# A change to a kernel

A Trainium2 kernel in raw Bass. Each change is traced through the code before it is run; then its result is given, and at the end why.

## The inputs

From the reference program:

~~~python
D_MODEL = 1024
BATCH = 1
SEQ = 256
DEPTH = 2
N_EVEN = (DEPTH + 1) // 2
N_ODD = DEPTH // 2
A_WIDTH = D_MODEL // 2
A_HEADS = 4
A_HEAD_DIM = A_WIDTH // A_HEADS
MLSTM_CHUNK = 128
CONV_WIDTH = 5
B_WIDTH = D_MODEL - A_WIDTH
B_GROUPS = 4
B_GROUP_DIM = B_WIDTH // B_GROUPS
SGU_CHUNK = 128
AB_IN = 4 * A_WIDTH + 4 * A_HEADS + 2 * B_WIDTH
C_HEADS = 16
C_NOPE = 64
C_ROPE = 32
C_V = 64
Q_LORA = 384
KV_LORA = 256
C_IN = Q_LORA + KV_LORA + C_ROPE
ROPE_BASE = 10000.0
Q_BLOCK = 128
D_FF = 4 * D_MODEL
EPS = 1e-6
DEPTH_2 = 1
N_HEADS = 16
HEAD_DIM = D_MODEL // N_HEADS
N_MIXERS = 2
CHUNK = 64
LEFT_CHUNKS = 8
BAND = (LEFT_CHUNKS + 1) * CHUNK
REL_CLIP = 128
N_REL = (CHUNK - 1) + REL_CLIP + 1
D_FF_2 = int(math.ceil(D_MODEL * 8 / 3 / 256) * 256)
N_A_LAYERS = (DEPTH_2 + N_MIXERS - 1) // N_MIXERS
RMS_EPS = 1e-6
_drawn_inputs = setup_inputs
def setup_inputs(seed=0):
    out = dict(first_inputs(seed))
    for name, value in second_inputs(seed + 1).items():
        if name != "x":
            out[name + "_2"] = value
    return out
def setup_inputs(seed=0):
    import zlib
    import numpy as np
    out = dict(_drawn_inputs(seed))
    spreads = {}
    factors = {'ab_norm': 2.903,
     'ab_head_g': 7.141,
     'ab_v_g': 7.022,
     'ab_bs': 7.614,
     'c_norm': 8.0,
     'c_q_g': 8.0,
     'c_kv_g': 8.0,
     'g_pre_mix_2': 3.263,
     'g_post_mix_2': 3.514,
     'g_pre_ffn_2': 3.67,
     'g_post_ffn_2': 4.847}
    for name, (base, spread) in spreads.items():
        noise = np.random.default_rng([zlib.crc32(name.encode()), seed]).standard_normal(out[name].shape)
        drawn = base * np.exp(spread * noise) if base else spread * noise
        out[name] = __import__('jax').numpy.asarray(drawn.astype(out[name].dtype))
    for name, factor in factors.items():
        out[name] = (out[name] * factor).astype(out[name].dtype)
    return out
~~~

## The kernel

This version passes the check below. Parts that the changes do not touch are left out, as marked.

~~~python
import math
from contextlib import ExitStack
import concourse.bass as bass
import numpy as np
from concourse import mybir
F32 = mybir.dt.float32
F32R = mybir.dt.float32r
I32 = mybir.dt.int32
ALU = mybir.AluOpType
ACT = mybir.ActivationFunctionType
AX = mybir.AxisListType
P = 128
D = 1024
KB = D // P
S = 256
TB = S // P
PIECE = 2048
RING = 3
EPS = 1e-6
NEG = -1.0e30
A_W, A_H, A_D, TAPS = 512, 4, 128, 5
PAD = (TAPS - 1) // 2
B_W, B_G = 512, 4
C_H, C_NOPE, C_ROPE, C_V = 16, 64, 32, 64
C_QK = C_NOPE + C_ROPE
# ... lines 26 to 30 left out
FC = D_FF // CH
H2, HD2, CHUNK = 16, 64, 64
# ... lines 33 to 38 stand in the diff
P_FFN0 = 16
P_CIN = P_FFN0 + 2 * FC
# ... lines 41 to 44 left out
P_V2 = P_FFN1 + 2 * FC
P_QK2 = P_V2 + 4
P_O2 = P_QK2 + 8
P_GLU = P_O2 + 4
PIECES = P_GLU + 3 * GC
QK_ORDER = (0, 2, 1, 3)
T_AB, T_AMIX, T_FFN0, T_C, T_LAT, T_CMIX, T_FFN1, T_2, T_2MIX, T_GLU = range(10)
# ... lines 52 to 74 left out
PAIRS = {t: (2, 3, 0, 1) if t == T_AMIX else tuple(range(T_BANKS[t])) for t in range(len(T_BANKS))}
# ... lines 76 to 81 left out
def build(nc, d, out):
    ctx = ExitStack()
    with ctx:
        def sb(name, shape, dt=F32):
            return ctx.enter_context(nc.sbuf_tensor(name, shape, dt))
        def sem(name):
            return ctx.enter_context(nc.semaphore(name))
# ... lines 89 to 99 left out
        g_hi = sb("g_hi", [P, 3, 2 * S], F32R)
        g_lo = sb("g_lo", [P, 3, 2 * S], F32R)
        ident = sb("ident", [P, P])
# ... lines 103 to 108 left out
        r_row = sb("r_row", [P, S])
# ... lines 110 to 127 left out
        arena = sb("arena", [P, ARENA])
# ... lines 129 to 141 left out
        ca = Carve()
# ... lines 143 to 150 left out
        hsum = ca(TB, A_W)
        decay = [g_act[:, :, :].rearrange("p u c -> p (u c)").rearrange("p (h c) -> p h c", h=A_H), ca(A_H, 3 * P)]
        score = g_mul[:, 0:2, :].rearrange("p u (b t) -> p u b t", b=4)
        ws_raw = g_act[:, 2, :].rearrange("p (g t) -> p g t", g=B_G)
# ... lines 155 to 177 stand in the diff
        qfT = cc(C_H, S)
# ... lines 179 to 209 left out
        piece_used = sem("piece_used")
# ... lines 211 to 215 left out
        ab_small = sem("ab_small")
# ... lines 217 to 227 left out
        dve_step = sem("dve_step")
        act_step = sem("act_step")
        vecs_turned = sem("vecs_turned")
# ... lines 231 to 236 stand in the diff
        x_ready = sem("x_ready")
# ... lines 238 to 241 left out
        acc_part = sem("acc_part")
# ... lines 243 to 250 stand in the diff
        evac_qk = sem("evac_qk")
# ... lines 252 to 257 left out
        row_ready = sem("row_ready")
# ... lines 259 to 265 left out
        m_stored = sem("m_stored")
        m_spread = [sem(f"m_spread{back}") for back in range(2)]
# ... lines 268 to 356 left out
        def bank(b, n=1):
            return psum[:, b:b + n, :].rearrange("p b c -> p (b c)")
# ... lines 359 to 392 left out
        def _(sp):
# ... lines 394 to 425 left out
            for tb in range(TB):
                sp.dma_start(x[:, tb, :], x_v[:, tb, :]).then_inc(x_loaded[tb], 16)
            halves = raw[:, 0, :].rearrange("p (k c) -> p k c", k=KB)
            sp.dma_start(halves[:, 0:KB // 2, :], SRC[P_QK][:, 0:KB // 2, :]).then_inc(first_half, 16)
# ... lines 430 to 436 stand in the diff
                    load_vec(sp, name).then_inc(vecs_loaded, 16)
            for n in range(RING, RING + 3):
                load_static(n)
            sp.dma_start(vg_row, d["ab_v_g"][0].partition_broadcast(P)).then_inc(vg_loaded, 16)
            sp.dma_start(pos_i[:, :], d["positions"][0].rearrange("(t p) -> p t", p=P),
                         allow_slow_non_contiguous=True).then_inc(pos_loaded, 16)
            sp.dma_start(rel_t[:, :], d["rel_bias_2"][0]).then_inc(rel_loaded, 16)
# ... lines 444 to 453 left out
            for tb in range(TB):
                for half in range(2):
                    cs = slice(half * 512, (half + 1) * 512)
                    sp.wait_ge(x_ready, X_AT["out"] + 2 * tb + half + 1)
                    sp.dma_start(out_v[:, tb, cs], x[:, tb, cs]).then_inc(x_stored, 16)
            sp.wait_ge(x_stored, 16 * 2 * TB)
        @block.gpsimd
        def _(pool):
            steps = [0]
            def step(ins):
                steps[0] += 1
                ins.then_inc(pool_step, 1)
                pool.wait_ge(pool_step, steps[0])
            pool.memset(ones[:, :], 1.0).then_inc(ones_ready, 1)
            step(pool.memset(ident[:, :], 0.0))
            pool.affine_select(out=ident[:, :], in_=ident[:, :], compare_op=ALU.not_equal, fill=1.0, base=0,
# ... lines 470 to 475 stand in the diff
                    pool.wait_ge(ss_act, SS_ACT.index(name) + 1)
# ... lines 477 to 487 left out
            def conv(j):
                pool.wait_ge(taps_ready, j + 1)
                dst = qk_conv[:, 2 * QK_ORDER[j] + 1, :]
                for t in range(1, TAPS):
                    ins = pool.tensor_tensor(dst, dst, taps[:, j % 2, (t - 1) * S:t * S], ALU.add)
# ... lines 493 to 510 stand in the diff
                    own = decay[back][:, :, b * P:(b + 1) * P]
                    ins = pool.affine_select(out=own, in_=own, compare_op=ALU.is_ge, fill=-NEG, base=0,
# ... lines 513 to 518 stand in the diff
            groups = vb[:, :, :].rearrange("p t (g c) -> p (t g) c", g=B_G)
# ... lines 520 to 531 left out
            pool.tensor_copy(kfT[C_NOPE:C_QK, 0:C_H, :],
                             krT[C_NOPE:C_QK, :].unsqueeze(1).to_broadcast([C_ROPE, C_H, S])).then_inc(kfT_rope, 1)
# ... lines 534 to 548 left out
        def _(act):
            steps = [0]
            def step(ins):
                steps[0] += 1
                ins.then_inc(act_step, 1)
                act.wait_ge(act_step, steps[0])
            def hi(n):
                if n >= PIECES:
                    return
                act.wait_ge(arrived[n % RING], 16 * (n // RING + 1))
                if n >= RING:
                    act.wait_ge(piece_used, n - RING + 1)
                for dst, src in zip(views(n, w_hi, False), views(n, raw, True)):
                    ins = act.activation(dst, src, ACT.Copy)
                ins.then_inc(hi_ready, 1)
            def hi_quarter(n, c):
                if c == 0:
                    act.wait_ge(arrived[n % RING], 16 * (n // RING + 1))
                    act.wait_ge(piece_used, n - RING + 1)
                cs = slice(c * PIECE // 4, (c + 1) * PIECE // 4)
                ins = act.activation(w_hi[:, n % RING, cs], raw[:, n % RING, cs], ACT.Copy)
                if c == 3:
                    ins.then_inc(hi_ready, 1)
# ... lines 572 to 576 left out
            def turn(t, *part_of):
                part_of = part_of or (None,)
                for at, q in list(enumerate(PAIRS[t]))[slice(*part_of)]:
                    act.wait_ge(turned, turned_base(t) + at + 1)
                    if t == T_FFN0 and q == PAIRS[T_AMIX][3]:
                        act.wait_ge(piece_used, P_AOUT + 4)
                    for k in range(2 * q, min(2 * q + 2, T_BLOCKS[t])):
                        g = gain(t, k)
                        ins = act.activation(h_hi[:, k, :], bank(4 + q)[:, (k % 2) * S:(k % 2 + 1) * S], ACT.Copy,
                                             scale=1.0 if g is None else g)
                    ins.then_inc(h_hi_ready, 1)
# ... lines 588 to 601 left out
            def row_out(n, b):
                act.wait_ge(row_spread, n + 1)
                act.activation(r_row[:, :], bank(b)[:, 0:S], ACT.Copy).then_inc(row_ready, 1)
            def rs(name, i=0):
                c = JOBS[name][0] + i
                return rstd[:, c:c + 1]
            load_vec(act, "ab_norm").then_inc(norm_loaded, 16)
            act.dma_start(gw_raw[:, :, :], w_in[:, :, 4 * A_W:4 * A_W + 16]).then_inc(gw_loaded, 16)
            act.wait_ge(vecs_turned, 1)
            act.activation(cols[:, 0:KB], bank(0)[:, 0:KB], ACT.Copy).then_inc(cols_ready, 1)
            act.wait_ge(cols_ready, 1)
            for c in range(2):
                turn(T_AB, 2 * c, 2 * c + 2)
                act.wait_ge((first_half, arrived[0])[c], 16)
# ... lines 616 to 634 stand in the diff
                b0 = 2 * QK_ORDER[j]
                act.activation(qkT[:, b0:b0 + 2, :], qk_conv[:, b0:b0 + 2, :], ACT.Silu)\
                    .then_inc(silu_done, 1)
# ... lines 638 to 647 left out
            for j in range(1, 4):
                hi(P_QK + j + RING)
                conv_taps(j - 1)
            act.wait_ge(rstd_ready, JOB_AT["ab1"] + 1)
# ... lines 652 to 657 stand in the diff
                               scale=rs(f"ab{tb}"))\
# ... lines 659 to 665 stand in the diff
            def decay_of(u):
# ... lines 667 to 681 stand in the diff
                act.activation(vb[:, tb, :], bank(tb), ACT.Gelu_apprx_tanh, scale=rs(f"ab{tb}"))\
                    .then_inc(evac_vb, 1)
            hi(P_VB + 1 + RING)
            hi(P_U + RING)
            act.wait_ge(piece_used, P_U + 2)
# ... lines 687 to 692 left out
            act.wait_ge(piece_used, P_OA + 2)
            for tb in range(TB):
                act.activation(oa[:, tb, :], bank(tb), ACT.Sigmoid, scale=rs(f"ab{tb}")).then_inc(evac_oa, 1)
# ... lines 696 to 745 left out
            for j in range(3):
                act.wait_ge(piece_used, P_UQ + j + 1)
                for tb in range(TB):
                    ins = act.activation(q_tok[:, tb, j * 512:(j + 1) * 512], bank(2 * j + tb), ACT.Copy,
                                         scale=float(C_QK) ** -0.5)
# ... lines 751 to 777 left out
            def copy_pc(h):
# ... lines 779 to 781 left out
                act.activation(probT_of(h), bank(2 + h % 2), ACT.Copy).then_inc(at_ptsb[0], 1)
# ... lines 783 to 795 left out
            turn(T_2)
            hi(P_V2 + RING - 1)
# ... lines 798 to 805 stand in the diff
                    act.activation(v2[:, tb, n * 512:(n + 1) * 512], bank(2 * n + tb), ACT.Copy,
                                   scale=r_both[:, tb:tb + 1]).then_inc(evac_v2, 1)
                hi(P_V2 + 2 * n + 1 + RING)
                if n == 0:
                    hi(P_V2 + 2 + RING)
            def copy_pt(h):
# ... lines 812 to 814 left out
                act.activation(probT_of(h)[:, 0:3 * P], bank(4 + h % 2)[:, 0:3 * P], ACT.Copy).then_inc(at_ptsb[1], 1)
            def exp2(h):
# ... lines 817 to 819 left out
                for qb, (c0, c1) in enumerate(((0, P), (P, 3 * P))):
                    ins = act.activation(prob2[:, h % 4, c0:c1], s2[:, h % 2, c0:c1], ACT.Exp, scale=-1.0,
                                         bias=nmax2[:, qb, h:h + 1], accum_out=psm2[:, qb, h:h + 1])
# ... lines 823 to 834 left out
            for p in range(6, H2 // 2 + 1):
                for h in (2 * p, 2 * p + 1):
                    if h < H2:
# ... lines 838 to 847 stand in the diff
                    act.wait_ge(acc_part, ACC_AT[stage] + 1)
                else:
                    act.wait_ge(piece_used, last + 1)
# ... lines 851 to 862 left out
            def glu_hi(c, r):
                act.wait_ge(mul_out, hb + c + 1)
                act.activation(g_hi[:, r, :], g_mul[:, r, :], ACT.Copy).then_inc(g_hi_ready, 1)
# ... lines 866 to 889 left out
        def _(dve):
            steps = [0]
            def step(ins):
                steps[0] += 1
                ins.then_inc(dve_step, 1)
                dve.wait_ge(dve_step, steps[0])
            def lo(n):
                if n >= PIECES:
                    return
                dve.wait_ge(hi_ready, n + 1)
                for dst, src, high in zip(views(n, w_lo, False), views(n, raw, True), views(n, w_hi, False)):
                    ins = dve.tensor_tensor(dst, src, high, ALU.subtract)
                ins.then_inc(lo_ready, 1)
# ... lines 903 to 915 left out
            def turn(t, *part_of):
                part_of = part_of or (None,)
                for at, q in list(enumerate(PAIRS[t]))[slice(*part_of)]:
                    dve.wait_ge(h_hi_ready, t_base(t) + at + 1)
                    for k in range(2 * q, min(2 * q + 2, T_BLOCKS[t])):
                        g = gain(t, k)
                        ins = dve.scalar_tensor_tensor(
                            out=h_lo[:, k, :], in0=bank(4 + q)[:, (k % 2) * S:(k % 2 + 1) * S],
                            scalar=1.0 if g is None else g, in1=h_hi[:, k, :], op0=ALU.mult, op1=ALU.subtract)
                    ins.then_inc(h_lo_ready, 1)
            def rs(name, i=0):
                c = JOBS[name][0] + i
                return rstd[:, c:c + 1]
            def rs_wait(name):
                dve.wait_ge(rstd_ready, JOB_AT[name] + 1)
            def residual(stage, last, tb, half, jobs=None):
# ... lines 932 to 935 left out
                else:
                    dve.wait_ge(acc_part, ACC_AT[stage] + 2 * half + tb + 1)
                xh = x[:, tb, half * 512:(half + 1) * 512]
                dve.scalar_tensor_tensor(out=xh, in0=bank(2 * tb + half), scalar=rs(jobs[tb]) if jobs else 1.0,
                                         in1=xh, op0=ALU.mult, op1=ALU.add).then_inc(x_ready, 1)
# ... lines 941 to 952 left out
            def diagonal(cols_of_r):
                for tb in range(TB):
                    dve.tensor_scalar(diag[:, tb, :], ident[:, :], cols_of_r[tb], None, ALU.mult)\
                        .then_inc(diag_ready, 1)
# ... lines 957 to 963 stand in the diff
                cs = slice(c * PIECE // 2, (c + 1) * PIECE // 2)
                dve.wait_ge((hi_half, hi_ready)[c], 1)
# ... lines 966 to 995 stand in the diff
                dve.tensor_tensor(qk_pad[:, b0:b0 + 2, PAD:PAD + S],
                                  bank(QK_ORDER[j]).rearrange("p (b t) -> p b t", b=2),
                                  r_row[:, :].unsqueeze(1).to_broadcast([P, 2, S]), ALU.mult).then_inc(evac_qk, 1)
                dve.wait_ge(evac_qk, j + 1)
            def conv(j):
                b = 2 * QK_ORDER[j]
                for t in range(TAPS):
                    dst, src, w = qk_conv[:, b, :], qk_pad[:, b, t:t + S], col("ab_conv", 8 * t + b)
                    if t == 0:
                        ins = dve.tensor_scalar(dst, src, w, None, ALU.mult)
                    else:
                        ins = dve.scalar_tensor_tensor(out=dst, in0=src, scalar=w, in1=dst,
                                                       op0=ALU.mult, op1=ALU.add)
                    if t < TAPS - 1:
                        step(ins)
# ... lines 1011 to 1031 stand in the diff
            qk_out(3)
# ... lines 1033 to 1040 stand in the diff
                dve.wait_ge(s_ready, h + 1)
                src = bank(2 + h % 2)
                w = decay[back][:, h, :]
# ... lines 1044 to 1047 left out
                ins.then_inc(g_ready, 1)
            def unit_out(u):
# ... lines 1050 to 1056 stand in the diff
                step(dve.reciprocal(dinv, dmax))
                for tb in range(TB):
# ... lines 1059 to 1068 left out
            def vb_squares():
# ... lines 1070 to 1073 left out
                dve.tensor_reduce(ssq[:, c0:c0 + 8], sq_g, AX.X, ALU.add).then_inc(ss_dve, 1)
# ... lines 1075 to 1086 left out
            for u in range(2 * A_H):
# ... lines 1088 to 1093 left out
                    vb_squares()
                if u == 2:
# ... lines 1096 to 1111 stand in the diff
            for tb in range(TB):
                dve.tensor_tensor(xn[:, tb, 0:A_W], hsum[:, tb, :], oa[:, tb, :], ALU.mult).then_inc(xn_ready, 1)
            lo(P_OA + 1 + RING)
# ... lines 1115 to 1279 left out
            for j in range(8):
# ... lines 1281 to 1283 left out
                dve.wait_ge(piece_used, P_QK2 + j + 1)
# ... lines 1285 to 1294 left out
                if j < 7:
                    lo(P_QK2 + j + RING)
            for p in range(6, H2 // 2):
                bias_max(2 * p)
# ... lines 1299 to 1307 stand in the diff
                step(dve.scalar_tensor_tensor(out=xn[:, tb, :], in0=bank(2 * tb, 2), scalar=pre,
                                              in1=row, op0=ALU.mult, op1=ALU.mult))
                rs_wait(job)
                for half in range(2):
                    cs = slice(half * 512, (half + 1) * 512)
                    dve.scalar_tensor_tensor(out=x[:, tb, cs], in0=xn[:, tb, cs], scalar=rs(job),
                                             in1=x[:, tb, cs], op0=ALU.mult, op1=ALU.add).then_inc(x_ready, 1)
# ... lines 1315 to 1322 left out
            def glu_scale(c, r, n_gate):
                dve.wait_ge(piece_used, n_gate + 1)
                dve.tensor_tensor(g_act[:, r, :].rearrange("p (f t) -> p f t", f=2),
                                  bank(4 + 2 * r).rearrange("p (f t) -> p f t", f=2),
                                  r_row[:, :].unsqueeze(1).to_broadcast([P, 2, S]), ALU.mult).then_inc(gate_scaled, 1)
# ... lines 1328 to 1362 left out
        def _(pe):
            def product(dst, stat, mov, first, last, shared=False):
                pe.matmul(dst, stat[0], mov[0], start=first, stop=False, skip_group_check=shared)
                pe.matmul(dst, stat[0], mov[1], start=False, stop=False, skip_group_check=shared)
                return pe.matmul(dst, stat[1], mov[0], start=False, stop=last, skip_group_check=shared)
            def h_block(k, tb=None, t=None):
                if tb is None:
                    return h_hi[:, k, :], h_lo[:, k, :]
                if t == T_2MIX:
                    at = (k % 2) * S + tb * P
                    return [mix_part(t, k // 2, a, b)[:, at:at + P] for a, b in ((h_hi, g_hi), (h_lo, g_lo))]
                return h_hi[:, k, tb * P:(tb + 1) * P], h_lo[:, k, tb * P:(tb + 1) * P]
# ... lines 1375 to 1403 left out
            def h_wait(t, k):
                pe.wait_ge(h_lo_ready, t_base(t) + PAIRS[t].index(k // 2) + 1)
# ... lines 1406 to 1419 left out
            def stationary(slot, t, b, first_use=False):
                for i in range(4):
                    stationary_slice(slot, t, b, i, first_use=first_use)
# ... lines 1423 to 1447 left out
            def moving(first, banks, t=None):
                for j in range(2):
                    for i in range(4):
                        moving_slice(first, j, banks, i, t)
            def out_cols(act_of, n_slot, tb, h, first, last):
                wh = w_hi[:, n_slot, :].rearrange("p (k c) -> p k c", k=2)
                wl = w_lo[:, n_slot, :].rearrange("p (k c) -> p k c", k=2)
                for k in range(2):
                    ins = product(bank(2 * tb + h), act_of(k, tb),
                                  (wh[:, k, h * 512:(h + 1) * 512], wl[:, k, h * 512:(h + 1) * 512]),
                                  first and k == 0, last and k == 1)
                return ins
# ... lines 1460 to 1476 left out
            def out_last_two(act_before, slot_before, act_of, n_slot, ready):
                out_block(act_before, slot_before, 0, False, False)
                ready()
                out_block(act_of, n_slot, 0, False, True).then_inc(acc_part, 1)
                out_block(act_before, slot_before, 1, False, False).then_inc(piece_used, 1)
                out_block(act_of, n_slot, 1, False, True).then_inc(piece_used, 1)
            def mixed(t, j):
                k0 = 2 * PAIRS[t][j]
                return lambda k, tb: h_block(k0 + k, tb, t)
            def mixed_wait(first, t, j):
                split(first + j)
                h_wait(t, 2 * PAIRS[t][j])
            def out_product(first, t, js, between=None):
                for j in js:
                    mixed_wait(first, t, j)
                    out_piece(mixed(t, j), (first + j) % RING, j == 0, between if j == js[-1] else None)
            def spread_row(n, b):
                pe.wait_ge(diag_ready, 2 * n + 2)
                for tb in range(TB):
                    ins = pe.matmul(bank(b)[:, tb * P:(tb + 1) * P], ones[:, :], diag[:, tb, :], start=True, stop=True)
                ins.then_inc(row_spread, 1)
# ... lines 1498 to 1504 left out
            pe.transpose(bank(0)[:, 0:KB], vecs[0:KB, :], ident[0:KB, 0:KB]).then_inc(vecs_turned, 1)
# ... lines 1506 to 1511 left out
            for g in range(2):
# ... lines 1513 to 1516 left out
                for f in range(2):
                    for k in range(4 * g, 4 * g + 4):
                        if f == 0 and k % 2 == 0:
                            h_wait(T_AB, k)
                        ins = product(bank(0)[:, f * S:(f + 1) * S],
                                      (wh[:, k, f * P:(f + 1) * P], wl[:, k, f * P:(f + 1) * P]),
# ... lines 1523 to 1565 stand in the diff
                if h == 0:
# ... lines 1567 to 1576 left out
            def unit_pv(u):
                h, back = u // 2, u % 2
# ... lines 1579 to 1589 left out
            def unit_step(u):
                if u % 2 == 1 and u // 2 + 1 < A_H:
                    head_scores(u // 2 + 1)
                unit_pv(u)
# ... lines 1594 to 1602 left out
            for j in range(2):
                for i in range(4):
                    moving_slice(P_U, j, (6, 7), i)
                    if j == 0 and i == 0:
# ... lines 1607 to 1623 stand in the diff
                turn(T_AMIX, parts=[(0, 0, 4, 1), (1, 0, 4, 2)])
            mixed_wait(P_AOUT, T_AMIX, 0)
            out_block(mixed(T_AMIX, 0), P_AOUT % RING, 1, True, False)
            pe.wait_ge(evac_oa, 2)
            out_block(mixed(T_AMIX, 0), P_AOUT % RING, 0, True, False).then_inc(piece_used, 1)
            out_product(P_AOUT, T_AMIX, range(1, 2), turn_heads)
            out_product(P_AOUT, T_AMIX, range(2, 3))
            mixed_wait(P_AOUT, T_AMIX, 3)
# ... lines 1632 to 1742 left out
            def c_turn(h):
# ... lines 1744 to 1749 left out
                for kb in range(2):
                    for qb in range(2):
                        at = kb * S + qb * P
# ... lines 1753 to 1755 left out
            def c_pv(h):
# ... lines 1757 to 1762 left out
                for kb in range(2):
                    for g in (h - 1, h):
                        rows = slice(C_V * (g % 2), C_V * (g % 2 + 1))
# ... lines 1766 to 1776 left out
            mixed_wait(P_COUT, T_CMIX, 3)
            out_seam(mixed(T_CMIX, 3), (P_COUT + 3) % RING, X_AT["ffn1"])
            ffn(P_FFN1, FC, T_FFN1, X_AT["ffn1"], X_AT["fin"])
            for i in range(4):
                moving_slice(P_V2, 0, (0, 1), i, T_2)
                if i == 1:
# ... lines 1783 to 1794 stand in the diff
                if p == 0:
# ... lines 1796 to 1798 left out
                for qb, (c0, c1) in enumerate(((0, P), (P, 3 * P))):
                    for g in range(2):
                        rows = slice(HD2 * g, HD2 * (g + 1))
# ... lines 1802 to 1814 left out
            def pv2(p):
# ... lines 1816 to 1826 left out
            def begin2(p):
                if p < H2 // 2:
                    scores2(p)
                if p >= 2:
                    pv2(p - 2)
            def end2(p):
                if 1 <= p <= H2 // 2:
                    turn2(p - 1)
            for j in range(8):
# ... lines 1836 to 1838 left out
                for i in range(4):
                    stationary_slice((P_QK2 + j) % RING, T_2, 6 + j % 2, i)
                    if j >= 2 and i == 1:
# ... lines 1842 to 1854 stand in the diff
            hb, first = 2 * FC, P_GLU
# ... lines 1856 to 1912 left out
~~~

## The check

Each version is built for the chip and then run in the instruction-level simulator with its race detector on. The run must end, and the outputs must be finite and agree with the reference within bounds. A version can fail by a data race, a semaphore race, a deadlock, NaN or inf, wrong values, a read of memory that it has not written, or a refusal by the build. The simulator fills memory that was never written with NaN and refuses most reads of bytes that still belong to an earlier tile.

## Change 1, to the kernel above

~~~diff
--- before.py
+++ after.py
@@ -33,6 +33,8 @@
 REL_CLIP = 128
 N_REL = CHUNK - 1 + REL_CLIP + 1
 EXT = 384
+QUAD = 32
+ROWS = QUAD + A_H
 D_FF2 = 2816
 GC = D_FF2 // CH
 P_QK, P_VA, P_VB, P_U, P_OA, P_AOUT = 0, 4, 6, 8, 10, 12
@@ -155,23 +157,28 @@
         wsT = ca(B_G, P)
         vg_row = ca(B_W)
         gw_raw = ca(KB, 16)
-        gb_row = ca(16)
-        gates = ca(4, 8)
-        g_abs = ca(4, 4)
-        g_exp = ca(4, 4)
-        g_ln = ca(4, 4)
-        cumf = ca(2, S)
-        a_row = ca(2, S)
-        m_row = ca(2, S)
-        mt_row = ca(2, S)
+        gb_col = ca(2)
+        f_row = ca(S)
+        i_row = ca(S)
+        g_abs = ca(S)
+        g_exp = ca(S)
+        g_ln = ca(S)
+        cumf = ca(S)
+        a_row = ca(S)
+        m_row = ca(S)
+        mt_row = ca(S)
         ones_row = ca(S)
-        a_col = ca(TB, 8)
-        e_col = ca(TB, 8)
+        a_col = ca(TB, ROWS)
+        e_col = ca(TB, ROWS)
         dmax = ca(2)
         dinv = ca(2)
         taps = xn
-        gw_hi = sb("gw_hi", [P, KB, 16], F32R)
-        gw_lo = sb("gw_lo", [P, KB, 16], F32R)
+        gw_hi, gw_lo = [t[:, 0:2, :].rearrange("p u (k c) -> p (u k) c", c=P) for t in (g_hi, g_lo)]
+        def gate_groups(q, padded):
+            if padded is None:
+                return gw_raw[:, :, :].rearrange("p k (d e) -> p k d e", d=2)[:, :, :, q * A_H:(q + 1) * A_H]
+            at = (1 - q) * 2 * QUAD
+            return padded[:, :, at:at + 2 * QUAD].rearrange("p k (d c) -> p k d c", d=2)[:, :, :, 0:A_H]
         cc = Carve()
         q_tok = cc(TB, C_H * C_QK)
         kfT = cc(C_H, S)
@@ -231,6 +238,8 @@
         cols_ready = sem("cols_ready")
         gw_hi_ready = sem("gw_hi_ready")
         gw_ready = sem("gw_ready")
+        gw_zero = sem("gw_zero")
+        rows_zero = sem("rows_zero")
         ss_act = sem("ss_act")
         ss_dve = sem("ss_dve")
         rstd_ready = sem("rstd_ready")
@@ -243,8 +252,6 @@
         gates_done = sem("gates_done")
         gate_abs = sem("gate_abs")
         gate_ln = sem("gate_ln")
-        gates_ready = sem("gates_ready")
-        rows_turned = sem("rows_turned")
         rows_ready = sem("rows_ready")
         cols_turned = sem("cols_turned")
         gcols_ready = sem("gcols_ready")
@@ -430,7 +437,10 @@
             sp.dma_start(halves[:, KB // 2:, :], SRC[P_QK][:, KB // 2:, :]).then_inc(arrived[0], 16)
             for n in range(1, RING):
                 load_static(n)
-            sp.dma_start(gb_row, d["ab_gate_b"][0].partition_broadcast(P)).then_inc(ab_small, 16)
+            for g in range(4):
+                q, back = g % 2, g // 2
+                sp.dma_start(gb_col[back * QUAD:back * QUAD + A_H, q:q + 1],
+                             d["ab_gate_b"][0, g * A_H:(g + 1) * A_H].unsqueeze(1)).then_inc(ab_small, 16)
             sp.dma_start(ws_raw[:, :, :], d["ab_ws"][0].rearrange("g t s -> t g s")).then_inc(ws_loaded, 16)
             for name in VEC:
                 if name != "ab_norm":
@@ -470,6 +480,9 @@
                                pattern=[[-1, P]], channel_multiplier=1).then_inc(ident_ready, 1)
             step(pool.memset(mhalf[:, :], -0.5))
             step(pool.memset(mone[:, :], -1.0))
+            for t in (g_hi, g_lo):
+                ins = pool.memset(t[:, 0:2, :].bitcast(F32), 0.0)
+                ins.then_inc(gw_zero, 1)
             def rms(name):
                 c0, n, w = JOBS[name]
                 if name in SS_ACT:
@@ -493,18 +506,19 @@
                     if t < TAPS - 1:
                         step(ins)
                 ins.then_inc(conv_pool, 1)
-            conv(0)
-            conv(1)
             pool.wait_ge(rows_ready, 1)
             m_out = m_dram.ap()
-            for b, back, t0 in ((0, slice(0, 2), 0), (2, slice(0, 2), P), (1, slice(0, 1), P), (1, slice(1, 2), 0)):
-                pool.dma_start(m_out[:, back, b, :], m_row[0:A_H, back, t0:t0 + P]).then_inc(m_stored, 16)
+            for back, b, n, t0 in ((0, 0, 2, 0), (1, 1, 2, 0), (0, 2, 1, P), (1, 0, 1, 0)):
+                pool.dma_start(m_out[:, back, b:b + n, :],
+                               m_row[back * QUAD:back * QUAD + A_H, t0:t0 + n * P].rearrange("h (b t) -> h b t", b=n))\
+                    .then_inc(m_stored, 16)
+            conv(0)
             pool.wait_ge(vecs_turned, 2)
             pool.wait_ge(m_stored, 64)
             for back in range(2):
                 pool.dma_start(decay[back], bass.AP(m_dram, back * 3 * P, [[0, P], [6 * P, A_H], [1, 3 * P]]))\
                     .then_inc(m_spread[back], 16)
-            conv(2)
+            conv(1)
             for back in range(2):
                 pool.wait_ge(m_spread[back], 16)
                 for b in (0, 2):
@@ -513,6 +527,7 @@
                                              pattern=[[0, A_H], [(1, -1)[back], P]],
                                              channel_multiplier=(-1, 1)[back])
                 ins.then_inc(m_masked, 1)
+            conv(2)
             conv(3)
             rms("vb")
             c0 = JOBS["vb"][0]
@@ -616,19 +631,22 @@
                 cs = slice(c * PIECE // 2, (c + 1) * PIECE // 2)
                 act.activation(w_hi[:, 0, cs], raw[:, 0, cs], ACT.Copy).then_inc((hi_half, hi_ready)[c], 1)
             act.wait_ge(gw_loaded, 16)
-            act.activation(gw_hi[:, :, :], gw_raw[:, :, :], ACT.Copy).then_inc(gw_hi_ready, 1)
+            act.wait_ge(gw_zero, 1)
+            for q in range(2):
+                ins = act.activation(gate_groups(q, gw_hi), gate_groups(q, None), ACT.Copy)
+            ins.then_inc(gw_hi_ready, 1)
             for tb in range(TB):
                 act.wait_ge(x_loaded[tb], 16)
                 squares(x[:, tb, :], JOBS["ab0"][0] + tb)
             hi(1)
             hi(2)
+            row_out(0, 6)
             act.wait_ge(vecs_turned, 2)
             act.activation(wsT[:, :, :], bank(1).rearrange("p (g t) -> p g t", g=B_G), ACT.Copy)
             act.activation(cols[:, KB:], bank(3)[:, KB:VECS], ACT.Copy).then_inc(cols_ready, 1)
-            row_out(0, 6)
             act.wait_ge(gate_abs, 1)
-            step(act.activation(g_exp[:, :, :], g_abs[:, :, :], ACT.Exp, scale=-1.0))
-            act.activation(g_ln[:, :, :], g_exp[:, :, :], ACT.Ln, bias=1.0).then_inc(gate_ln, 1)
+            step(act.activation(g_exp[0:ROWS, :], g_abs[0:ROWS, :], ACT.Exp, scale=-1.0))
+            act.activation(g_ln[0:ROWS, :], g_exp[0:ROWS, :], ACT.Ln, bias=1.0).then_inc(gate_ln, 1)
             def silu(j):
                 act.wait_ge(conv_done, j + 1)
                 act.wait_ge(conv_pool, j + 1)
@@ -652,6 +670,7 @@
             hi(P_VA + RING)
             conv_taps(3)
             silu(0)
+            silu(1)
             act.wait_ge(piece_used, P_VA + 2)
             for tb in range(TB):
                 act.activation(v_ext[:, tb, :, 0:A_D], bank(4 + tb).rearrange("p (h e) -> p h e", h=A_H), ACT.Copy,
@@ -659,7 +678,7 @@
                     .then_inc(evac_v, 1)
             hi(P_VA + 1 + RING)
             act.wait_ge(cols_turned, 1)
-            tc = bank(6)[:, 0:32].rearrange("p (q t e) -> p q t e", q=2, t=TB)
+            tc = bank(6)[:, 0:4 * ROWS].rearrange("p (q t e) -> p q t e", q=2, t=TB)
             act.activation(a_col[:, :, :], tc[:, 0], ACT.Copy).then_inc(gcols_ready, 1)
             act.activation(e_col[:, :, :], tc[:, 1], ACT.Exp, scale=-1.0).then_inc(gcols_ready, 1)
             act.wait_ge(gcols_ready, 2)
@@ -667,15 +686,15 @@
                 h, back = u // 2, u % 2
                 act.wait_ge(m_masked, back + 1)
                 w = decay[back][:, h, :]
-                at = back * A_H + h
+                at = back * QUAD + h
                 for s0, (c0, c1) in enumerate([((0, 256), (256, 384)), ((0, 128), (128, 384))][back]):
                     ins = act.activation(w[:, c0:c1], w[:, c0:c1], ACT.Exp, bias=a_col[:, s0, at:at + 1], scale=-1.0)
                 ins.then_inc(w_ready, 1)
             for u in range(2 * A_H):
                 decay_of(u)
-            silu(1)
+                if u == 3:
+                    hi(P_VB + RING)
             silu(2)
-            hi(P_VB + RING)
             silu(3)
             act.wait_ge(piece_used, P_VB + 2)
             for tb in range(TB):
@@ -798,8 +817,9 @@
             squares_x(("fin0", "fin1"), X_AT["fin"], (3, 4))
             hi(P_V2 + RING)
             squares_x(("pre0", "pre1"), X_AT["pre"])
-            row_out(1, 5)
             for n in range(2):
+                if n == 1:
+                    row_out(1, 5)
                 act.wait_ge(piece_used, P_V2 + 2 * n + 2)
                 act.wait_ge(r_both_ready, 1)
                 for tb in range(TB):
@@ -838,10 +858,15 @@
                         exp2(h)
                 for h in (2 * p - 2, 2 * p - 1):
                     copy_pt(h)
+                if p == 6:
+                    hi_quarter(P_O2 + 2, 0)
                 if p == 7:
                     mix_hi(T_2MIX, 2, at_pv[1], OUT2[2])
+                    hi_quarter(P_O2 + 2, 1)
+                    hi_quarter(P_O2 + 2, 2)
+            hi_quarter(P_O2 + 2, 3)
             mix_hi(T_2MIX, 3, at_pv[1], OUT2[3])
-            for j in range(-1, 2):
+            for j in range(2):
                 hi(P_O2 + j + RING)
             def squares_acc(stage, last, tb, job, pre):
                 if tb == 0:
@@ -957,7 +982,10 @@
             step(dve.memset(qk_pad[:, :, 0:PAD], 0.0))
             step(dve.memset(qk_pad[:, :, PAD + S:], 0.0))
             step(dve.memset(v_ext[:, :, :, A_D:A_D + 1], 1.0))
-            step(dve.memset(ones_row[0:A_H, :], 1.0))
+            step(dve.memset(ones_row[0:ROWS, :], 1.0))
+            for t in (cumf, m_row):
+                step(dve.memset(t[0:ROWS, :], 0.0))
+            dve.memset(gb_col[0:ROWS, :], 0.0).then_inc(rows_zero, 1)
             dve.wait_ge(cols_ready, 1)
             for c in range(2):
                 turn(T_AB, 2 * c, 2 * c + 2)
@@ -966,30 +994,42 @@
                 dve.tensor_tensor(w_lo[:, 0, cs], raw[:, 0, cs], w_hi[:, 0, cs], ALU.subtract)\
                     .then_inc((lo_half, lo_ready)[c], 1)
             dve.wait_ge(gw_hi_ready, 1)
-            dve.tensor_tensor(gw_lo[:, :, :], gw_raw[:, :, :], gw_hi[:, :, :], ALU.subtract).then_inc(gw_ready, 1)
+            dve.wait_ge(gw_zero, 2)
+            for q in range(2):
+                ins = dve.tensor_tensor(gate_groups(q, gw_lo), gate_groups(q, None), gate_groups(q, gw_hi),
+                                        ALU.subtract)
+            ins.then_inc(gw_ready, 1)
             dve.wait_ge(ident_ready, 1)
             rs_wait("ab1")
             diagonal([rs("ab0"), rs("ab1")])
             lo(1)
+            dve.wait_ge(gates_done, 1)
+            dve.wait_ge(row_ready, 1)
+            dve.wait_ge(ab_small, 64)
+            fg = f_row[0:ROWS, :]
+            step(dve.tensor_tensor(fg, bank(7)[0:ROWS, 0:S], r_row[0:ROWS, :], ALU.mult))
+            dve.tensor_tensor(i_row[0:ROWS, :], bank(7)[2 * QUAD:2 * QUAD + ROWS, 0:S],
+                              r_row[2 * QUAD:2 * QUAD + ROWS, :], ALU.mult)
+            step(dve.tensor_scalar(fg, fg, gb_col[0:ROWS, 1:2], None, ALU.add))
+            dve.scalar_tensor_tensor(out=g_abs[0:ROWS, :], in0=fg, scalar=-1.0, in1=fg, op0=ALU.mult, op1=ALU.max)\
+                .then_inc(gate_abs, 1)
             lo(2)
-            dve.wait_ge(gates_done, 1)
-            dve.wait_ge(ab_small, 16)
-            for tb in range(TB):
-                ins = dve.scalar_tensor_tensor(out=gates[:, 2 * tb:2 * tb + 2, :],
-                                               in0=bank(7)[:, 16 * tb:16 * tb + 16].rearrange("p (a b) -> p a b", a=2),
-                                               scalar=rs(f"ab{tb}"), in1=gb_row.rearrange("p (a b) -> p a b", a=2),
-                                               op0=ALU.mult, op1=ALU.add)
-            step(ins)
-            fg = gates[:, :, A_H:2 * A_H]
-            dve.scalar_tensor_tensor(out=g_abs[:, :, :], in0=fg, scalar=-1.0, in1=fg, op0=ALU.mult, op1=ALU.max)\
-                .then_inc(gate_abs, 1)
             dve.wait_ge(cols_ready, 2)
             dve.tensor_tensor(gain2[:, :], cols[:, VEC["final_norm"]:VEC["final_norm"] + KB],
                               cols[:, VEC["g_pre_mix_2"]:VEC["g_pre_mix_2"] + KB], ALU.mult)
             dve.wait_ge(gate_ln, 1)
-            dve.scalar_tensor_tensor(out=fg, in0=fg, scalar=0.0, in1=g_ln[:, :, :], op0=ALU.min, op1=ALU.subtract)\
-                .then_inc(gates_ready, 1)
-            dve.wait_ge(row_ready, 1)
+            step(dve.scalar_tensor_tensor(out=fg, in0=fg, scalar=0.0, in1=g_ln[0:ROWS, :], op0=ALU.min,
+                                          op1=ALU.subtract))
+            one = ones_row[0:ROWS, :]
+            fore, back_ = slice(0, A_H), slice(QUAD, ROWS)
+            step(dve.tensor_tensor_scan(cumf[fore, :], one[fore, :], f_row[fore, :], 0.0, ALU.mult, ALU.add))
+            step(dve.tensor_tensor_scan(cumf[back_, ::-1], one[back_, :], f_row[back_, ::-1], 0.0, ALU.mult, ALU.add))
+            step(dve.scalar_tensor_tensor(out=a_row[0:ROWS, :], in0=i_row[0:ROWS, :], scalar=gb_col[0:ROWS, 0:1],
+                                          in1=cumf[0:ROWS, :], op0=ALU.add, op1=ALU.subtract))
+            step(dve.tensor_tensor_scan(m_row[fore, :], a_row[fore, :], a_row[fore, :], 0.0, ALU.max, ALU.max))
+            step(dve.tensor_tensor_scan(m_row[back_, ::-1], a_row[back_, ::-1], a_row[back_, ::-1], 0.0,
+                                        ALU.max, ALU.max))
+            dve.tensor_tensor(mt_row[0:ROWS, :], cumf[0:ROWS, :], m_row[0:ROWS, :], ALU.add).then_inc(rows_ready, 1)
             def qk_out(j):
                 dve.wait_ge(piece_used, P_QK + j + 1)
                 b0 = 2 * QK_ORDER[j]
@@ -1011,21 +1051,9 @@
                 ins.then_inc(conv_done, 1)
             qk_out(0)
             lo(3)
-            conv(0)
             qk_out(1)
             lo(4)
-            dve.wait_ge(rows_turned, 1)
-            rows = bank(6, 2)[0:A_H, :].rearrange("p (d q t) -> p d q t", d=2, q=2)
-            one = ones_row[0:A_H, :]
-            step(dve.tensor_tensor_scan(cumf[0:A_H, 0, :], one, rows[:, 0, 1, :], 0.0, ALU.mult, ALU.add))
-            step(dve.tensor_tensor_scan(cumf[0:A_H, 1, ::-1], one, rows[:, 1, 1, ::-1], 0.0, ALU.mult, ALU.add))
-            step(dve.tensor_tensor(a_row[0:A_H, :, :], rows[:, :, 0, :], cumf[0:A_H, :, :], ALU.subtract))
-            step(dve.tensor_tensor_scan(m_row[0:A_H, 0, :], a_row[0:A_H, 0, :], a_row[0:A_H, 0, :], 0.0,
-                                        ALU.max, ALU.max))
-            step(dve.tensor_tensor_scan(m_row[0:A_H, 1, ::-1], a_row[0:A_H, 1, ::-1], a_row[0:A_H, 1, ::-1], 0.0,
-                                        ALU.max, ALU.max))
-            dve.tensor_tensor(mt_row[0:A_H, :, :], cumf[0:A_H, :, :], m_row[0:A_H, :, :], ALU.add)\
-                .then_inc(rows_ready, 1)
+            conv(0)
             qk_out(2)
             lo(5)
             conv(1)
@@ -1033,8 +1061,8 @@
             lo(6)
             conv(2)
             lo(7)
+            conv(3)
             lo(8)
-            conv(3)
             def weigh(u):
                 h, back = u // 2, u % 2
                 dve.wait_ge(w_ready, u + 1)
@@ -1050,7 +1078,7 @@
                 h, back = u // 2, u % 2
                 dve.wait_ge(o_ready, u + 1)
                 o = bank(4 + u % 2)[:, 0:2 * (A_D + 1)].rearrange("p (t e) -> p t e", t=TB)
-                at = back * A_H + h
+                at = back * QUAD + h
                 den = o[:, :, A_D]
                 step(dve.tensor_tensor(dmax, den, e_col[:, :, at], ALU.max))
                 step(dve.scalar_tensor_tensor(out=dmax, in0=den, scalar=-1.0, in1=dmax, op0=ALU.mult, op1=ALU.max))
@@ -1096,16 +1124,16 @@
                     lo(P_VB + 1 + RING)
                 if u == 4:
                     lo(P_U + RING)
-                if u == 6:
+                if u == 5:
                     sgu_gate()
-            lo(P_U + 1 + RING)
+                    lo(P_U + 1 + RING)
+            turn(T_AMIX, 0, 2)
             unit_out(2 * A_H - 1)
-            lo(P_OA + RING)
             heads = hsum[:, :, :].rearrange("p t (g c) -> p (t g) c", g=A_H)
             step(dve.tensor_tensor(sq_g, heads, heads, ALU.mult))
             c1 = JOBS["ha"][0]
             dve.tensor_reduce(ssq[:, c1:c1 + 8], sq_g, AX.X, ALU.add).then_inc(ss_dve, 1)
-            turn(T_AMIX, 0, 2)
+            lo(P_OA + RING)
             rs_wait("ha")
             step(dve.tensor_tensor(heads, heads, rstd[:, c1:c1 + 8].unsqueeze(2).to_broadcast([P, 8, 128]), ALU.mult))
             dve.wait_ge(evac_oa, 2)
@@ -1299,9 +1327,10 @@
                 bias_max(2 * p + 1)
                 normalise2(2 * p)
                 normalise2(2 * p + 1)
+            lo(P_O2 + 2)
             mix_lo(T_2MIX, 2, OUT2[2])
             mix_lo(T_2MIX, 3, OUT2[3])
-            for j in range(-1, 2):
+            for j in range(2):
                 lo(P_O2 + j + RING)
             def post_norm(tb, job, pre, row):
                 dve.wait_ge(ss_act, SS_ACT.index(job) + 1)
@@ -1523,43 +1552,33 @@
                                       h_block(k), k == 0 and f == 0, k == KB - 1, True)
             ins.then_inc(piece_used, 1)
             spread_row(0, 6)
-            def gate_product(n):
-                tb, k = n // KB, n % KB
-                ins = product(bank(7)[:, 16 * tb:16 * tb + 16], h_block(k, tb), (gw_hi[:, k, :], gw_lo[:, k, :]),
+            pe.wait_ge(gw_ready, 1)
+            for k in range(KB):
+                ins = product(bank(7)[0:3 * QUAD + A_H, 0:S],
+                              (gw_hi[:, k, 0:3 * QUAD + A_H], gw_lo[:, k, 0:3 * QUAD + A_H]), h_block(k),
                               k == 0, k == KB - 1)
-                if n == TB * KB - 1:
-                    ins.then_inc(gates_done, 1)
+            ins.then_inc(gates_done, 1)
             pe.wait_ge(ws_loaded, 16)
             for g in range(B_G):
                 pe.transpose(bank(1)[:, g * P:(g + 1) * P], ws_raw[:, g, :], ident[:, :])
             pe.wait_ge(vecs_loaded, 16 * (len(VEC) - 1))
             pe.transpose(bank(3)[:, 0:VECS], vecs[:, :], ident[0:VECS, 0:VECS]).then_inc(vecs_turned, 1)
             split(P_QK + 1)
-            pe.wait_ge(gw_ready, 1)
-            for i in range(4):
-                stationary_slice((P_QK + 1) % RING, T_AB, QK_ORDER[1], i, lambda k: gate_product(4 * i + k % 4))
+            stationary((P_QK + 1) % RING, T_AB, QK_ORDER[1])
             split(P_QK + 2)
             pe.wait_ge(cols_ready, 2)
             stationary((P_QK + 2) % RING, T_AB, QK_ORDER[2])
-            pe.wait_ge(gates_ready, 1)
-            pe.wait_ge(row_ready, 1)
-            for dq in range(4):
-                for tb in range(TB):
-                    at = dq * S + tb * P
-                    src = gates[:, 2 * tb + dq // 2, (dq % 2) * A_H:(dq % 2 + 1) * A_H]
-                    ins = pe.transpose(bank(6, 2)[0:A_H, at:at + P], src, ident[:, :])
-            ins.then_inc(rows_turned, 1)
             split(P_QK + 3)
             stationary((P_QK + 3) % RING, T_AB, QK_ORDER[3])
-            moving(P_VA, (4, 5))
             pe.wait_ge(rows_ready, 1)
+            pe.wait_ge(row_ready, 1)
             for q, rows in enumerate((a_row, mt_row)):
                 for tb in range(TB):
-                    for back in range(2):
-                        at = 16 * q + 8 * tb + A_H * back
-                        ins = pe.transpose(bank(6)[:, at:at + A_H], rows[0:A_H, back, tb * P:(tb + 1) * P],
-                                           ident[0:A_H, 0:A_H])
+                    at = (2 * q + tb) * ROWS
+                    ins = pe.transpose(bank(6)[:, at:at + ROWS], rows[0:ROWS, tb * P:(tb + 1) * P],
+                                       ident[0:ROWS, 0:ROWS])
             ins.then_inc(cols_turned, 1)
+            moving(P_VA, (4, 5))
             pe.wait_ge(evac_qk, 3)
             moving(P_VB, (0, 1))
             def head_scores(h):
@@ -1607,17 +1626,19 @@
                         head_scores(0)
                     if j == 0 and i >= 2:
                         unit_step(i - 2)
-                    if j == 1 and i % 2:
-                        unit_step(2 + i // 2)
+                    if j == 1 and i >= 1:
+                        unit_step(1 + i)
             pe.wait_ge(evac_vb, 2)
             for j in range(2):
                 for i in range(4):
                     moving_slice(P_OA, j, (0, 1), i, half=1 - j)
-                    if i % 2:
-                        unit_step(4 + 2 * j + i // 2)
-                    if j == 0 and i == 3:
+                    if j == 0 and i % 2:
+                        unit_step(5 + i // 2)
+                    if j == 0 and i == 2:
                         sgu_mix()
-                    if j == 1 and i == 2:
+                    if j == 1 and i == 0:
+                        unit_step(7)
+                    if j == 1 and i == 1:
                         turn(T_AMIX, parts=[(0, 4, 8, None), (1, 4, 8, None)])
             def turn_heads():
                 pe.wait_ge(unit_done, 2 * A_H)
@@ -1783,12 +1804,11 @@
                     turn_late(X_AT["fin"])
             for i in range(4):
                 moving_slice(P_V2, 1, (0, 1), i, T_2)
-            moving_slice(P_V2 + 2, 0, (2, 3), 0)
-            spread_row(1, 5)
-            for i in range(1, 4):
-                moving_slice(P_V2 + 2, 0, (2, 3), i)
-            for i in range(4):
-                moving_slice(P_V2 + 2, 1, (2, 3), i)
+            for j in range(2):
+                for i in range(4):
+                    moving_slice(P_V2 + 2, j, (2, 3), i)
+                    if j == 1 and i == 0:
+                        spread_row(1, 5)
             def scores2(p):
                 if p % 2 == 0:
                     pe.wait_ge(evac_qk2, p + 2)
@@ -1842,13 +1862,35 @@
                         begin2(j - 2)
                     if j >= 2 and i == 3:
                         end2(j - 2)
-            for p in range(6, H2 // 2 + 2):
-                begin2(p)
-                end2(p)
-            out_product(P_O2, T_2MIX, range(2))
+            def o2_cols(j, tb, h):
+                return out_cols(mixed(T_2MIX, j), (P_O2 + j) % RING, tb, h, j == 0, j == 3)
+            def o2_block(j, tb):
+                for h in range(2):
+                    ins = o2_cols(j, tb, h)
+                return ins
+            begin2(6)
+            end2(6)
+            mixed_wait(P_O2, T_2MIX, 0)
+            o2_cols(0, 0, 0)
+            scores2(7)
+            h_wait(T_2MIX, 2)
+            o2_cols(0, 0, 1)
+            pv2(5)
+            end2(7)
+            mixed_wait(P_O2, T_2MIX, 1)
+            o2_cols(1, 0, 0)
+            pv2(6)
+            end2(8)
+            o2_cols(1, 0, 1)
+            pv2(7)
+            o2_block(0, 1).then_inc(piece_used, 1)
             mixed_wait(P_O2, T_2MIX, 2)
-            out_last_two(mixed(T_2MIX, 2), (P_O2 + 2) % RING, mixed(T_2MIX, 3), (P_O2 + 3) % RING,
-                         lambda: mixed_wait(P_O2, T_2MIX, 3))
+            o2_block(2, 0)
+            o2_block(1, 1).then_inc(piece_used, 1)
+            mixed_wait(P_O2, T_2MIX, 3)
+            o2_block(3, 0).then_inc(acc_part, 1)
+            for j in (2, 3):
+                o2_block(j, 1).then_inc(piece_used, 1)
             for tb in range(TB):
                 for g in range(2):
                     turn_x(X_AT["glu"], tb, g, 2 * tb + g + 1)
~~~

### Trace

1. Hunks in order.
- Constants: QUAD=32, ROWS=36.
- Arena: `gb_col`, `f_row`, `i_row`, one-row `cumf/a_row/m_row/mt_row`; `a_col/e_col` are 36 wide; `gw_hi/gw_lo` become views of `g_hi/g_lo`.
- Semaphores: adds `gw_zero`, `rows_zero`; drops `gates_ready`, `rows_turned`.
- SP: four small DMAs into `gb_col`, `ab_small` to 64.
- Pool: two memsets on `g_hi/g_lo`; `m_row` stores in new pieces; convs later.
- ACT: padded gate copy, `row_out(0, 6)` earlier, 36-row Exp/Ln, silu and hi moves, `hi_quarter` of P_O2+2.
- DVE: memsets of `ones_row`, `cumf`, `m_row`, `gb_col`; padded `gw_lo`; gates and scans in rows; lo/turn/conv moves.
- PE: gate product into bank 7, 36-row transposes into bank 6, unit steps and `sgu_mix` moved, `spread_row(1, 5)` moved, O2 blocks interleaved.

2. Padded weights. `t[:, 0:2, :]` is 2x512, viewed as 8 blocks of 128. For q=1, `at=0`, so forget gates fill columns 0-3 and 32-35; for q=0, `at=64`, so input gates fill 64-67 and 96-99. The product takes columns 0-99 (3*32+4=100). Are the other columns defined? Pool zeroes `t[:, 0:2, :]` of both tiles. ACT waits `gw_zero` 1 before writing `gw_hi`, and DVE waits `gw_zero` 2 before `gw_lo`. Both increments come from one queue, with `g_hi` first. PE waits `gw_ready`. Closed.

3. Gate product operands. Output `bank(7)[0:100, 0:256]` is 1 KiB within one bank; eight k blocks, start at k=0, stop at k=7. DVE reads rows 0-35 and rows 64-99, with `r_row` at the same rows. Each instruction has one PSUM and one SBUF tensor input, so the one-PSUM-input rule and the two-SBUF quadrant rule in the Trainium skill's VectorE and PSUM pages both hold. The backward scans use `one[back_, :]` and `f_row[back_, ::-1]`, or `a_row[back_, ::-1]` twice, all starting at partition 32. Legal.

4. Unused rows 4-31. `f_row` and `i_row` there are first written with products of zero columns, hence 0 at that point. `cumf` and `m_row` are not scanned there, but `step(dve.memset(t[0:ROWS, :], 0.0))` wrote them. `a_row` and `mt_row` are computed over all 36 rows. The transposes read 0:36. For these rows only `gb_col` remains: its rows 4-31 are written by `dve.memset(gb_col[0:ROWS, :], 0.0).then_inc(rows_zero, 1)`.

5. Who orders `gb_col`'s two writers? The memset covers rows 0-35, both columns. The DMAs write `gb_col[back * QUAD:back * QUAD + A_H, q:q + 1]`:
- g=0: rows 0-3, column 0
- g=1: rows 0-3, column 1
- g=2: rows 32-35, column 0
- g=3: rows 32-35, column 1

All four lie inside the memset's range. The bias must land after the zeros.

6. Is `rows_zero` waited for? The name is new, so every use is in the diff: `rows_zero = sem("rows_zero")` and the increment on the memset. There is no `wait_ge(rows_zero, ...)` on SP or anywhere else. Does some other wait on SP follow the DVE memset? Between the `load_static(n)` calls for n=1,2 and the new DMAs nothing is added. The waits inside `load_static` are left out. Its calls for n=1,2 are first fills of the ring, so slot reuse gives them nothing to wait for. Even a hidden wait on an older semaphore would need a DVE increment issued after the `gb_col` memset. The next printed DVE increments are those of `turn`, `lo_half` and `lo_ready` for piece 0, consumers of data that SP itself loads. SP's first three pieces need none of these.

7. Does DVE order itself after the DMAs? `dve.wait_ge(ab_small, 64)` stands after `gates_done` and `row_ready`, long after the memset. It protects the reads `gb_col[0:ROWS, 1:2]` and `gb_col[0:ROWS, 0:1]`, not the earlier memset. The preceding memsets are followed only by waits on `dve_step`. So neither direction is ordered: DMA writes and the DVE memset overlap freely. If the DMA lands first, the biases are also erased. This is a write-write race on SBUF.

8. Would something stop the kernel earlier? Four DMAs give 64 on `ab_small`, and the wait is for 64. PE's `spread_row(0, 6)` needs the diagonals, produced after `gw_ready` and `rs_wait("ab1")`; ACT's squares precede, so nothing waits backwards. `row_out(0, 6)` comes after `spread_row` and before `gate_abs`, matching DVE's `row_ready` wait. Bank 6 is rewritten by the transposes only after `row_ready`; they span 4*36=144 columns. No cycle.

9. Pool waits `rows_ready` before `conv(0)`. `rows_ready` needs `gate_ln`, which ACT issues before the `conv_taps` calls, and DVE reaches it before `qk_out(0)`. The stores write blocks 0,1,2 for back=0 and 1,2,0 for back=1: block 0 takes t0=0 forward, block 2 takes P forward, and back=1 block 0 takes 0. The old table wrote back=1 as block 0 from 0, block 2 from P, block 1 from 0. The new one writes blocks 1,2 from 0 and P, and block 0 from 0: the same.

10. O2 tail. Each (tb, h) accumulator gets j=0,1,2,3 once, start at j=0 and stop at j=3. `piece_used` rises after `o2_block(0, 1)`, `(1, 1)`, `(2, 1)`, `(3, 1)`: four, as before; `acc_part` rises once. `hi_quarter(P_O2 + 2, 3)` precedes `mix_hi(T_2MIX, 3, ...)`, and `lo(P_O2 + 2)` needs only that. PE's later pairs need banks whose lines are left out; nothing printed contradicts them.

11. Weighing. The certain fault is in steps 5-7: `gb_col` has two unordered writers on every schedule, near the start of the kernel, and the semaphore made for ordering them has no waiter. The build has no printed ground to refuse, and no cycle precedes it. The forecast is that the race detector reports the DMA into `gb_col` against the DVE memset.

Verdict before the run: it fails with a data race (chance of passing: 4 in 100).

### Result

The version failed with a data race.

~~~text
RaceCondition: Single-core race (core 0)
WRITE(arena) without proper synchronization with prior op WRITE(arena) which is DVE instruction #7, but this WRITE is only synchronized with DVE instructions through #0. The current op is SDMA packets on HWDGE queue of SP (qSPDynamicHW) engines 0,1,2,3 (#6 on engine 0).
Prior Instruction I-1605 : DVE Memset wait:S[dve_step]>=6 out=[dt.float32@arena_set+12968:[[16640, 36], [1, 2]]] mode=Const constant=0  update:S[rows_zero]++1
Current Instruction I-58 :  SP DMACopy out=[dt.float32@arena_set+12968:[[16640, 4], [1, 1]]] in=[dt.float32@in_ab_gate_b_set:[[1, 4], [1, 1]]] queue=qSPDynamicHW mode=Copy oob_is_err=True cce_op=AluOpType.bypass single_packet=False ant_dge_precooked=True  update:S[ab_small]+=16
~~~

## Trying a fix

Steps 5 to 7 found it: prior `Memset` I-1605 covers 36 rows and raises `rows_zero`; current `DMACopy` I-58 is the g=0 load at the same offset 12968. SP knows DVE only through #0, not #7. One SP wait before all four loads orders them.

~~~diff
--- before.py
+++ after.py
@@ -438,4 +438,5 @@
             for n in range(1, RING):
                 load_static(n)
+            sp.wait_ge(rows_zero, 1)
             for g in range(4):
                 q, back = g % 2, g // 2
~~~

The wait follows the last zeroing, so every bias load is ordered after it, and `ab_small` at 64 still guards the reads. The printed DVE memsets wait only on `dve_step`, so SP's later `ws_raw` and vector loads cannot close a cycle through them. The count stays 1 and no space changes. The remaining risk is a later fault in the moved bank use or the O2 tail, partly left out. Chance of passing: 90 in 100.

The patched version passed the check.

The run confirms that the added wait closes the reported race and that nothing printed or left out deadlocks behind it in the simulator; the patched version was not run on a chip. It cures the fault. It also orders more than the race needs: SP's later loads, `ws_raw` and the vectors among them, are now issued only after the DVE memset. Issuing the wait and the four bias loads right after the `ws_raw` and vector loads would also order them. No run tested the other hunks alone.

## Why change 1 failed

The deciding rule is that two writes of the same bytes by different processors need an ordering edge, whatever later wait guards the reads. The message and the code settle it here. The Trainium skill's architecture page calls unsynchronized access by independent engines a real hazard.

On a chip, a bias that lands before the memset is erased, and the gates are then wrong. How often that order would occur is not run.

The kernel before the change had one writer, the DMA into `gb_row`, and no memset of it.

The trace in hindsight. The forecast was right, with the right cause. Step 6 decided it by finding no waiter for `rows_zero`, with the overlap found in step 5 and the late wait in step 7. Step 6 argued past the left-out body of `load_static`, and the message's "through #0" bears out that no hidden wait ordered SP behind the memset. Step 10 left its bank hazards open on omitted lines. The patched version passed, which settles for the simulator the doubts about the moved bank use and the O2 tail.

To carry over. When a change adds a memset under a DMA destination to define the padding, and another engine issues the DMA, find what makes the DMA's issuing queue wait for the memset to finish: a wait on the memset's own increment, or a chain of waits through later increments. A declared and incremented semaphore orders nothing until something waits for it.
